# A change to a kernel

A Trainium2 kernel in raw Bass. Each change is traced through the code before it is run; then its result is given, and at the end why.

## The inputs

From the reference program:

~~~python
D_MODEL = 1024
BATCH = 1
SEQ = 256
DEPTH = 1
CHUNK = 64
N_LEFT_CHUNKS = 8
BAND = (N_LEFT_CHUNKS + 1) * CHUNK
D_MIX = D_MODEL
D_ATTN = D_MIX // 2
HEAD_DIM = 64
N_HEADS = D_ATTN // HEAD_DIM
D_POOL = D_MIX - D_ATTN
POOL_WINDOWS = (2, 4, 8, 16)
N_POOL_GROUPS = len(POOL_WINDOWS)
POOL_GROUP_DIM = D_POOL // N_POOL_GROUPS
REL_CLIP = 128
N_REL = 2 * REL_CLIP + 1
D_FF = 2816
D_IN = 3 * D_ATTN + D_POOL
EPS = 1e-6
NEG_INF = -1e30
DEPTH_2 = 2
N_MIXERS = 4
BLOCK_Q = 128
LN_EPS = 1e-5
RMS_EPS = 1e-6
DN_ALPHA = (2 * DEPTH_2) ** 0.25
DN_BETA = (8 * DEPTH_2) ** -0.25
ROPE_THETA = 500000.0
ROPE_FRACTION = 4
FOX_HEADS = 8
FOX_HEAD_DIM = D_MODEL // FOX_HEADS
DSA_HEADS = 8
DSA_HEAD_DIM = D_MODEL // DSA_HEADS
DSA_ROPE_DIM = DSA_HEAD_DIM // ROPE_FRACTION
DSA_NOPE_DIM = DSA_HEAD_DIM - DSA_ROPE_DIM
DSA_KV_RANK = 128
IDX_HEADS = 8
IDX_DIM = 64
IDX_ROPE_DIM = IDX_DIM // ROPE_FRACTION
TOPK_MAX = 256
RWKV_HEAD_DIM = 64
RWKV_HEADS = D_MODEL // RWKV_HEAD_DIM
def setup_inputs(seed=0):
    out = dict(first_inputs(seed))
    for name, value in second_inputs(seed + 1).items():
        if name != "x":
            out[name + "_2"] = value
    return out
def setup_inputs(seed=0):
    import zlib
    import numpy as np
    out = dict(_drawn_inputs(seed))
    spreads = {}
    factors = {'q_norm': 5.716, 'k_norm': 6.284, 'dsa_kv_norm_g_2': 8.0}
    for name, (base, spread) in spreads.items():
        noise = np.random.default_rng([zlib.crc32(name.encode()), seed]).standard_normal(out[name].shape)
        drawn = base * np.exp(spread * noise) if base else spread * noise
        out[name] = jnp.asarray(drawn.astype(out[name].dtype))
    for name, factor in factors.items():
        out[name] = (out[name] * factor).astype(out[name].dtype)
    return out
~~~

## The kernel

This version passes the check below. Parts that the changes do not touch are left out, as marked.

~~~python
from contextlib import ExitStack
import concourse.bass as bass
from concourse import mybir
F32 = mybir.dt.float32
F32R = mybir.dt.float32r
ALU = mybir.AluOpType
ACT = mybir.ActivationFunctionType
AX_X = mybir.AxisListType.X
P = 128
S = 256
NT = S // P
D = 1024
KD = D // P
FF = 2816
BANK = 512
EPS_RMS = 1e-6
EPS_LN = 1e-5
DN_ALPHA = (2 * 2) ** 0.25
BIG = 1e30
LOWEST = -3e38
HALF = KD // 2
# ... lines 22 to 29 left out
C_WIN = C_DN[0] + ND
C_WOUT = C_WIN + 8
# ... lines 32 to 40 left out
C_DG = C_DQ + 4
C_DO = C_DG + 4
N_CHUNKS = C_DO + 4
# ... lines 44 to 46 left out
PIECES = [(0, 1), (1, 1), (2, 2), (4, 2), (6, 2)]
N_PARTS = 2 * (len(PIECES) - 1)
def first_cols(i, c=None):
    k, n = PIECES[i]
    if c is None:
        return slice(2 * k * S, 2 * (k + n) * S)
# ... lines 53 to 64 stand in the diff
SPAN = KEYS[0] + KEYS[1]
SM_GQ, SM_GK, SM_PS, SM_BF, SM_EPS_RMS, SM_EPS_LN, SM_GAIN, SM_N = 0, 1, 2, 6, 14, 15, 16, 48
EY_ID, EY_ONES, EY_N = 0, 128, 256
CS_MASK, CS_MASKM, CS_N = 0, 256, 512
PA_BIAS, PA_BAND, PA_PW, PA_N = 0, 2048, 2048 + 1536, 4096
PB_UK, PB_UV, PB_CA, PB_SA, PB_CI, PB_SI, PB_KVG, PB_LOADED = 0, 768, 1792, 1856, 1920, 1952, 1984, 2112
PB_FOX = 2368
PB_SB, PB_KVT, PB_KIT, PB_KI, PB_KV, PB_KR, PB_WI, PB_KVS = 2368, 2752, 3008, 3264, 3520, 3776, 4032, 4048
def build(nc, a, out):
    ctx = ExitStack()
    with ctx:
        def sb(name, shape, dt=F32):
            return ctx.enter_context(nc.sbuf_tensor(name, shape, dt))
        def sem(name):
            return ctx.enter_context(nc.semaphore(name))
# ... lines 80 to 83 left out
        X = sb("X", [P, NT, D])
        XN = sb("XN", [P, NT, D])
        xt = sb("xt", [P, KD, 2, S], F32R)
        xth, xtl = xt[:, :, 0, :], xt[:, :, 1, :]
# ... lines 88 to 90 left out
        gains = sb("gains", [P, 4, D])
# ... lines 92 to 96 left out
        st = sb("st", [P, 128])
        wf = sb("wf", [P, KD * H2])
        wf_both = sb("wf_both", [P, KD * WF_ROWS], F32R)
        ps = ctx.enter_context(nc.psum_tensor("ps", [P, 8, BANK], F32))
# ... lines 101 to 106 left out
        ss = st[:, 0:2]
        rms = st[:, 2:4]
        rstd = st[:, 4:6]
        bns = st[:, 6:30].rearrange("p (t i c) -> p t i c", t=2, i=2)
        mv = st[:, 30:34].rearrange("p (t c) -> p t c", t=2)
        nmax = st[:, 34:50].rearrange("p (h t) -> p h t", t=2)
        sums = st[:, 50:66].rearrange("p (h t) -> p h t", t=2)
        rinv = st[:, 66:82].rearrange("p (h t) -> p h t", t=2)
# ... lines 115 to 120 stand in the diff
            return v.rearrange(shape, **kw) if shape else v
        h_sb = view(work, 0, NG * S, "p (g s) -> p g s", g=NG)
        gu_sb = view(work, NG * S, 4 * S, "p (b u s) -> p b u s", b=2, u=2)
        ffn_row = view(work, NG * S + 4 * S, S)
        x_turned = view(work, 7700 - KD * S, KD * S, "p (k s) -> p k s", k=KD)
        idle = XN[:, 1, 0:P]
# ... lines 127 to 133 left out
        u_sb = view(work, 2048, 1024, "p (t c) -> p t c", t=NT)
# ... lines 135 to 138 left out
        band = view(par, PA_BAND, 1536, "p (g s) -> p g s", g=4)
# ... lines 140 to 151 left out
        bias2 = gains[:, 1:4, :].rearrange("p a c -> p (a c)").rearrange("p (h k) -> p h k", h=H2)
# ... lines 153 to 198 left out
        hi_ready, lo_ready, chunk_used = sem("hi_ready"), sem("lo_ready"), sem("chunk_used")
# ... lines 200 to 221 left out
        ln_order = sem("ln_order")
        var_ready, std_ready = sem("var_ready"), sem("std_ready")
        kv_sumsq, kv_rms, rope_order = sem("kv_sumsq"), sem("kv_rms"), sem("rope_order")
        kv_ready, kr_ready, ki_ready, misc_copied = sem("kv_ready"), sem("kr_ready"), sem("ki_ready"), sem("misc_copied")
        qi_rest, qi_ready = sem("qi_rest"), sem("qi_ready")
        q_out, q_parts, q_turned, qt_psum, q3_ready = sem("q_out"), sem("q_parts"), sem("q_turned"), sem("qt_psum"), sem("q3_ready")
        kr_spread, k_psum, k3_ready, v_psum = sem("kr_spread"), sem("k_psum"), sem("k3_ready"), sem("v_psum")
        gate_psum, gate_raw = sem("gate_psum"), sem("gate_raw")
        ktr_psum, kit_ready, krt_ready = sem("ktr_psum"), sem("kit_ready"), sem("krt_ready")
# ... lines 231 to 237 stand in the diff
        SCALE3 = (ROPE + NOPE) ** -0.5
        WI_SCALE = DI ** -0.5 * HI ** -0.5
        block = ctx.enter_context(nc.Block())
        @block.sync
        def _(sp):
            def chunk(c, src):
                if c >= RING:
                    sp.wait_ge(lo_ready, c - RING + 1)
                n = src.shape[-1]
                sp.dma_start(raw[:, c % RING, 0:n], src).then_inc(raw_landed[c % RING], 16)
            def gate_up(f, blocks):
                with sp.Fori(*blocks) as j:
                    for i in range(4):
                        slot = (C_GU[f] + i) % RING
                        sp.wait_ge(lo_ready, C_GU[f] + i - RING + 1 + 4 * j)
                        sp.dma_start(raw[:, slot, :], a[f"gu{f}"][bass.ds(4 * j + i, 1)].rearrange("o p n -> p (o n)")).then_inc(raw_landed[slot], 16)
            def x_piece(k):
                sp.dma_start(x_turned[:, k:k + 2, :], a["xt"][k // 2]).then_inc(xt_landed[k // 2], 16)
            def weight_piece(i):
                sp.dma_start(raw_first[:, first_cols(i)], a[f"first{i}"]).then_inc(part_landed[i], 16)
# ... lines 258 to 263 left out
            for c in range(2):
                i = len(PIECES) - 1
                sp.dma_start(raw_first[:, first_cols(i, c)], a[f"first{i}_{c}"]).then_inc(raw_landed[c], 16)
            for i in range(2):
                cols = slice(i * D, (i + 1) * D)
                sp.dma_start(raw[:, 2, cols], a[f"third{i}"]).then_inc(part_landed[len(PIECES) - 1] if i < 1 else raw_landed[2], 16)
            chunk(3, a["gu0"][3])
            for t in range(NT):
                sp.dma_start(X[:, t, :], a["x"][t]).then_inc(x_landed[t], 16)
            sp.dma_start(eye[:, :], a["eye"]).then_inc(eye_landed, 16)
            gate_up(0, (1, 3))
            sp.dma_start(cst[:, :], a["cst"]).then_inc(cst_landed, 16)
            sp.dma_start(par[:, :], a["par1"]).then_inc(par_landed, 16)
            sp.dma_start(wf[:, :], a["wf"]).then_inc(wf_landed, 16)
# ... lines 278 to 288 left out
            sp.dma_start(gains[:, 0, :], a["gains"][0]).then_inc(gain0_landed, 16)
# ... lines 290 to 294 left out
            sp.wait_ge(resid_done, 8)
            sp.dma_start(par[:, 0:PB_LOADED], a["par2"]).then_inc(par2_landed, 16)
# ... lines 297 to 305 left out
            sp.wait_ge(neg_ready[1], 2 * H2)
            for i in range(1, 4):
                sp.dma_start(gains[:, i, :], a["gains"][i]).then_inc(gains_landed, 16)
            sp.wait_ge(x2_ready, 2)
            sp.dma_start(gains[:, 0, :], a["gains"][4]).then_inc(gain4_landed, 16)
# ... lines 311 to 313 left out
                chunk(C_DQ + i, a["dq"][i])
            for i in range(4):
                chunk(C_DG + i, a["dg"][i])
            for i in range(4):
                chunk(C_DO + i, a["do"][i])
            for n in (1, 0, 2, 3):
# ... lines 320 to 327 stand in the diff
        def _(pe):
            def three(o, xh, xl, wh, wl, start, stop):
                pe.matmul(o, xh, wh, start=start, stop=False)
                pe.matmul(o, xh, wl, start=False, stop=False)
                return pe.matmul(o, xl, wh, start=False, stop=stop)
            def both_halves(bank, wh, wl, k, first, last):
                x = xt[:, k, :, :].rearrange("p a s -> p (a s)")
                small = ps[:, bank, S:2 * S], wl, xth[:, k, :]
                if last:
                    pe.matmul(*small, start=False, stop=False)
                    return pe.matmul(ps[:, bank, :], wh, x, start=False, stop=True)
                pe.matmul(ps[:, bank, :], wh, x, start=first, stop=False)
                return pe.matmul(*small, start=False, stop=False)
            def tile_sums(bank, wh, wl, u, ks, middle=None):
                w = [slice(k * S + u * P, k * S + (u + 1) * P) for k in ks]
                def high(i):
                    x = xt[:, ks[i], :, :].rearrange("p a s -> p (a s)")
                    return pe.matmul(ps[:, bank, :], wh[:, w[i]], x, start=ks[i] == 0, stop=ks[i] == KD - 1)
                high(0)
                for i, k in enumerate(ks):
                    pe.matmul(ps[:, bank, S:2 * S], wl[:, w[i]], xth[:, k, :], start=False, stop=False)
                for i in range(1, len(ks)):
                    m = high(i)
                    if middle and i == 2:
                        middle()
                return m
            def pair_sums(banks, wh, wl):
                def high(u, k):
                    x = xt[:, k, :, :].rearrange("p a s -> p (a s)")
                    return pe.matmul(ps[:, banks[u], :], wh[:, k * S + u * P:k * S + (u + 1) * P], x, start=k == 0, stop=k == KD - 1)
                for u in range(2):
                    high(u, 0)
                for u in range(2):
                    for k in range(KD):
                        pe.matmul(ps[:, banks[u], S:2 * S], wl[:, k * S + u * P:k * S + (u + 1) * P], xth[:, k, :], start=False, stop=False)
# ... lines 363 to 382 left out
            def by_tokens(c, k0, kn, cols, banks, first, last, ready=None, end=None):
                wh, wl = take(c)
                def product(k, t):
                    return three(ps[:, banks[t], 0:cols],
                                 xth[:, k0 + k, t * P:(t + 1) * P], xtl[:, k0 + k, t * P:(t + 1) * P],
                                 wh[:, k * cols:(k + 1) * cols], wl[:, k * cols:(k + 1) * cols],
# ... lines 389 to 402 left out
                m.then_inc(chunk_used, 1)
            def rstd_to_row(i, bank):
                pe.wait_ge(eye_landed, 16)
                pe.wait_ge(rstd_ready, i + 2 if i else 1)
                for t in range(NT):
                    m = pe.transpose(ps[:, bank, t * P:(t + 1) * P], rstd[:, t:t + 1].broadcast_to([P, P]), ident)
                m.then_inc(row_psum, 1)
            def turn_gated(i, gate, p):
                pe.wait_ge(a_done[i], 4 * p + 4)
                for k in (2 * p, 2 * p + 1):
                    for t in range(NT):
# ... lines 414 to 423 stand in the diff
                            m = three(ps[:, 2 * nb + t, :],
                                      xth[:, HALF + k, t * P:(t + 1) * P], xtl[:, HALF + k, t * P:(t + 1) * P],
                                      wh[:, k * BANK:(k + 1) * BANK], wl[:, k * BANK:(k + 1) * BANK], False, k == HALF - 1)
                        m.then_inc(chunk_used if t else acc_part, 1)
            def first_product(n, k):
                if k == HALF - 1:
                    rest_of_input(n)
                input_ready(n, k, 2)
            def ffn(f, n):
                def gate_and_up(j, i):
# ... lines 434 to 441 left out
                    wh, wl = whi[:, c % RING, :], wlo[:, c % RING, :]
                    if opening:
                        input_ready(n, 0, HALF)
                        tile_sums(0, wh, wl, 0, range(HALF))
                        rest_of_input(n)
                        tile_sums(1, wh, wl, 1, range(HALF))
                        for k in range(HALF, KD):
                            input_ready(n, k)
                            both_halves(0, wh[:, k * S:k * S + P], wl[:, k * S:k * S + P], k, False, k == KD - 1)
                        m = tile_sums(1, wh, wl, 1, range(HALF, KD))
                    elif in_halves:
                        pe.wait_ge(part_lo, N_PARTS + 1)
                        for u in range(2):
                            tile_sums(2 * i + u, wh, wl, u, range(HALF))
                        pe.wait_ge(lo_ready, 3)
                        for u in range(2):
                            m = tile_sums(2 * i + u, wh, wl, u, range(HALF, KD))
                    elif not static or j or f:
# ... lines 460 to 468 left out
                    m.then_inc(chunk_used, 1)
                def first_pair():
                    for step, (c, i) in enumerate(STEPS):
# ... lines 472 to 491 left out
                        if not whole:
                            for u in range(2):
                                m = high(KD - 1, u)
                            m.then_inc(chunk_used, 1)
# ... lines 496 to 506 left out
                def down(g, t, nb):
                    c = C_DN[f] + g
                    wh, wl = whi[:, c % RING, :], wlo[:, c % RING, :]
# ... lines 510 to 517 left out
                for g in range(ND):
                    pe.wait_ge(ht_lo, ND * f + g + 1)
                    take(C_DN[f] + g)
                    if g < ND - 1:
# ... lines 522 to 524 left out
                        m.then_inc(chunk_used, 1)
# ... lines 526 to 531 left out
                down(ND - 1, 1, 1).then_inc(chunk_used, 1)
# ... lines 533 to 554 left out
            def u_step(k):
                wh, wl = take(C_WIN + 6 + k // HALF)
# ... lines 557 to 559 left out
                if k % HALF == HALF - 1:
                    m.then_inc(chunk_used, 1)
# ... lines 562 to 581 left out
            def values1(pair):
# ... lines 583 to 585 left out
                heads = [(slice(DH1 * i, DH1 * (i + 1)), i, slice(DH1 * (2 * pair + i), DH1 * (2 * pair + i + 1))) for i in range(2)]
# ... lines 587 to 601 left out
            for h in range(H1):
# ... lines 603 to 605 left out
                        values1((h - 3) // 2)
                        turn_rinv((h - 3) // 2)
                    u_step(h + 1)
                else:
                    values1(2)
                    pe.wait_ge(par_landed, 16)
# ... lines 612 to 619 stand in the diff
                if h >= 2:
                    pe.wait_ge(pt_ready[0], h - 1)
                turn_probs(0, h, 6 + h % 2)
            def attention_out(nb, p):
                wh, wl = take(C_WOUT + nb)
                for k in (2 * p, 2 * p + 1):
                    w = slice(k * BANK, (k + 1) * BANK)
                    for t in range(NT):
                        m = three(ps[:, 4 + 2 * nb + t, :], a1h[:, k, t * P:(t + 1) * P], a1l[:, k, t * P:(t + 1) * P], wh[:, w], wl[:, w], k == 0, False)
                if p:
                    m.then_inc(chunk_used, 1)
# ... lines 631 to 663 left out
            for h in range(H2):
                c = C_FQK + h
                wh, wl = take(c)
# ... lines 667 to 671 left out
                pair_sums([4 + 2 * (h % 2), 5 + 2 * (h % 2)], wh, wl).then_inc(chunk_used, 1)
# ... lines 673 to 728 left out
            def one_tile(c, k0, kn, cols, bank, t, first, last, middle=None):
                wh, wl = take(c)
# ... lines 731 to 737 left out
                if t == NT - 1:
                    m.then_inc(chunk_used, 1)
# ... lines 740 to 836 left out
            def gate_share(h):
                t, k0 = h // 4, (h % 4) * 2
                wh, wl = take(C_DG + 2 + k0 // HALF)
                if h == 4:
                    pe.wait_ge(gate_raw, 1)
                for k in (k0, k0 + 1):
                    w = slice((k % HALF) * BANK, (k % HALF + 1) * BANK)
                    m = three(ps[:, 3, :], xth[:, k, t * P:(t + 1) * P], xtl[:, k, t * P:(t + 1) * P], wh[:, w], wl[:, w], k == 0, k == KD - 1)
                if h == 3:
                    m.then_inc(gate_psum, 1)
                if t and k % HALF == HALF - 1:
                    m.then_inc(chunk_used, 1)
# ... lines 849 to 873 left out
                if h >= 1:
                    values3(h - 1)
                if h == H3 - 3:
                    turn_gated(2, gate3, 0)
            pe.wait_ge(neg_ready[2], 2 * H3)
            by_tokens(C_DO, 0, HALF, BANK, [0, 1], True, False, ready=last_probs3)
# ... lines 880 to 886 stand in the diff
                if c >= N_CHUNKS:
                    return
                n = size[c]
                act.wait_ge(raw_landed[c % RING], 16 * (c // RING + 1))
                if c >= RING:
                    act.wait_ge(chunk_used, c - RING + 1)
# ... lines 893 to 895 left out
            def norm(r):
                if r:
                    act.wait_ge(resid_done, 4 * r)
                else:
                    act.wait_ge(chunk_used, 1)
                for t in range(NT):
                    if r == 0:
                        act.wait_ge(x_landed[t], 16)
                    act.activation(XN[:, t, :], X[:, t, :], ACT.Square, accum_out=ss[:, t:t + 1]).then_inc(sumsq_ready, 1)
                act.wait_ge(sumsq_ready, 2 * r + 2)
                act.activation(rms, ss, ACT.Sqrt, bias=eps_rms, scale=1.0 / D).then_inc(rms_ready, 1)
            def input_hi(n, k0, kn=HALF):
                for k in range(k0, k0 + kn):
# ... lines 909 to 914 left out
                    act.activation(xth[:, k, :], src, ACT.Copy, scale=gain).then_inc(xt_hi, 1)
# ... lines 916 to 918 left out
            def ffn(f):
# ... lines 920 to 922 left out
                def cross(j, i):
                    act.wait_ge(chunk_used, C_GU[f] + i + 1 + 4 * j)
# ... lines 925 to 927 left out
                def hidden_hi(g):
                    if g >= HTS:
                        act.wait_ge(chunk_used, C_DN[f] + g - HTS + 1)
# ... lines 931 to 952 left out
                with act.Fori(1, 5) as j:
                    for i in range(4):
# ... lines 955 to 957 left out
                        act.wait_ge(chunk_used, c - RING + 1 + 4 * j)
# ... lines 959 to 974 left out
            def exps(i, h):
                buf = [probs1, probs2, probs3][i]
                for t in range(NT):
                    act.wait_ge(neg_ready[i], 2 * h + t + 1)
                    p = buf[:, h % 2, COL[t]:COL[t] + KEYS[t]]
                    act.activation(p, p, ACT.Exp, bias=nmax[:, h, t:t + 1], scale=-1.0, accum_out=sums[:, h, t:t + 1]).then_inc(exp_done[i], 1)
# ... lines 981 to 1020 left out
            for nb in range(3):
                hi(C_WIN + 2 * nb + RING)
                if nb < 2:
                    act.wait_ge(chunk_used, C_WIN + 2 * nb + 2)
                    for t in range(NT):
                        act.activation(sq[:, nb, t, :], ps[:, 2 * nb + t, :], ACT.Square, scale=rstd[:, t:t + 1]).then_inc(qk_sq, 1)
                if nb == 1:
                    for n in range(2):
                        act.wait_ge(qk_ss, 2 * n + 2)
                        act.activation(qkss[:, n, :, :], qkss[:, n, :, :], ACT.Sqrt, bias=eps_rms, scale=1.0 / DH1).then_inc(qk_rms, 1)
# ... lines 1031 to 1033 left out
            act.wait_ge(chunk_used, C_WIN + 6)
            for t in range(NT):
                act.activation(v1[:, t, :], ps[:, 4 + t, :], ACT.Copy, scale=rstd[:, t:t + 1]).then_inc(v1_ready, 1)
            for b in range(2):
                act.wait_ge(qk1_psum, 3 + b)
                act.activation(k1t[:, 2 * b:2 * b + 2, :].rearrange("p k s -> p (k s)"), ps[:, 6 + b, :], ACT.Copy,
                               scale=sm[:, SM_GK:SM_GK + 1]).then_inc(k1_ready, 1)
            hi(C_WIN + 5 + RING)
            for h in range(H1):
# ... lines 1043 to 1045 left out
                if h == 6:
                    act.wait_ge(chunk_used, C_WIN + 8)
                    act.activation(u_sb[:, 0, :], ps[:, 2, :], ACT.Copy, scale=rstd[:, 0:1]).then_inc(u_ready, 1)
# ... lines 1049 to 1059 left out
            for g in range(4):
                act.wait_ge(y_psum, g // 2 + 1)
                act.activation(xth[:, 4 + g, :], ps[:, 2 + g // 2, (g % 2) * S:(g % 2) * S + S], ACT.Copy,
                               scale=sm[:, SM_PS + g:SM_PS + g + 1]).then_inc(p_hi, 1)
# ... lines 1064 to 1075 left out
            for nb in range(2):
                hi(C_FG + 2 * nb + RING)
                hi(C_FG + 2 * nb + 1 + RING)
                for t in range(NT):
                    act.activation(gate2[:, t, nb * BANK:(nb + 1) * BANK], ps[:, 2 * nb + t, :], ACT.Silu, scale=rstd[:, t:t + 1]).then_inc(gate_ready, 1)
# ... lines 1081 to 1087 left out
            act.activation(fe, fe, ACT.Ln, bias=1.0).then_inc(f_soft, 1)
            load_table(ACT.Exp)
            for h in range(H2):
# ... lines 1091 to 1096 left out
                act.wait_ge(chunk_used, C_FQK + h + 1)
# ... lines 1098 to 1104 left out
            act.activation(v2[:, 0, 0:BANK], ps[:, 2, :], ACT.Copy, scale=rstd[:, 0:1]).then_inc(v_act, 1)
# ... lines 1106 to 1108 left out
            act.wait_ge(chunk_used, C_FV + 4)
            act.activation(v2[:, 0, BANK:D], ps[:, 6, :], ACT.Copy, scale=rstd[:, 0:1]).then_inc(v_act, 1)
# ... lines 1111 to 1114 left out
            def ln_std(r, t):
                act.wait_ge(var_ready, 2 * r + t + 1)
                act.activation(rms[:, t:t + 1], mv[:, t, 1:2], ACT.Sqrt, bias=eps_ln).then_inc(std_ready, 1)
# ... lines 1118 to 1141 left out
            act.activation(kvs[:, 2:4], kvs[:, 0:2], ACT.Sqrt, bias=eps_rms, scale=1.0 / RANK).then_inc(kv_rms, 1)
# ... lines 1143 to 1153 left out
            def queries_out(nb):
                act.wait_ge(chunk_used, C_DQ + 2 * nb + 2)
                for t in range(NT):
                    act.activation(q3n[:, t, nb * BANK:(nb + 1) * BANK], ps[:, 4 + 2 * nb + t, :], ACT.Copy).then_inc(q_out, 1)
            def turned_out(nb):
                for p in (2 * nb, 2 * nb + 1):
                    act.wait_ge(qt_psum, p + 1)
                    act.activation(q3t[:, 2 * p:2 * p + 2, :].rearrange("p h s -> p (h s)"), ps[:, (2 if nb == 0 else 4) + p, :], ACT.Copy, scale=SCALE3).then_inc(q3_ready, 1)
# ... lines 1162 to 1184 left out
            act.wait_ge(chunk_used, C_DG + 2)
# ... lines 1186 to 1201 left out
            for h in range(2, H3):
                if h == 4:
                    act.wait_ge(gate_psum, 1)
                    act.activation(gate3[:, 0, BANK:D], ps[:, 3, :], ACT.Copy).then_inc(gate_raw, 1)
# ... lines 1206 to 1212 left out
            act.activation(gate3[:, 0, BANK:D], gate3[:, 0, BANK:D], ACT.Silu).then_inc(gate_ready, 1)
            act.wait_ge(chunk_used, C_DG + 4)
            act.activation(gate3[:, 1, BANK:D], ps[:, 3, :], ACT.Silu).then_inc(gate_ready, 1)
            hi(C_DG + 3 + RING)
            attn_hi(8, [6, 7], 4)
            load_table(ACT.Sqrt)
            ln_std(1, 0)
            act.wait_ge(last_stats, 2)
            act.activation(X[:, 0, 0:BANK], X[:, 0, 0:BANK], ACT.Identity, bias=neg_mean, scale=rstd[:, 0:1]).then_inc(last_normed, 1)
            ln_std(1, 1)
        @block.gpsimd
        def _(pool):
            def lo(c):
                n = size[c]
                pool.wait_ge(lo_ready, c)
                pool.wait_ge(hi_ready, c + 1)
                pool.tensor_tensor(wlo[:, c % RING, 0:n], raw[:, c % RING, 0:n], whi[:, c % RING, 0:n].bitcast(F32), ALU.subtract).then_inc(lo_ready, 1)
            for c in [C_WOUT + 1, C_WOUT + 2] + list(range(C_FO, C_DQ)):
# ... lines 1231 to 1233 left out
            def rotate_queries(nb):
# ... lines 1235 to 1239 left out
                for t in range(NT):
                    wide = lambda x: x.unsqueeze(1).broadcast_to([P, H3 // 2, x.shape[-1]])
                    pool.tensor_tensor(rope_qa[:, t], q[:, t, :, NOPE:P], wide(cos_a[:, t, :]), ALU.mult).then_inc(q_parts, 1)
                    pool.tensor_tensor(rope_qb[:, t, :, 0:half], q[:, t, :, NOPE + half:P], wide(sin_a[:, t, 0:half]), ALU.mult).then_inc(q_parts, 1)
                    pool.tensor_tensor(rope_qb[:, t, :, half:ROPE], q[:, t, :, NOPE:NOPE + half], wide(sin_a[:, t, half:ROPE]), ALU.mult).then_inc(q_parts, 1)
                pool.wait_ge(q_parts, 6 * nb + 6)
                for t in range(NT):
                    pool.tensor_tensor(q[:, t, :, NOPE:P], rope_qa[:, t], rope_qb[:, t], ALU.add).then_inc(q_turned, 1)
# ... lines 1248 to 1251 left out
            rotate_queries(1)
            pool.wait_ge(gain4_landed, 16)
            pool.wait_ge(gains_landed, 48)
            x = X[:, 0, 0:BANK]
            pool.wait_ge(last_normed, 1)
# ... lines 1257 to 1262 stand in the diff
                if c >= N_CHUNKS:
                    return
                n = size[c]
                dve.wait_ge(hi_ready, c + 1)
                dve.tensor_tensor(wlo[:, c % RING, 0:n], raw[:, c % RING, 0:n], whi[:, c % RING, 0:n].bitcast(F32), ALU.subtract).then_inc(lo_ready, 1)
            def norm(r):
                dve.wait_ge(rms_ready, r + 1)
                dve.reciprocal(rstd, rms).then_inc(rstd_ready, 1)
            def input_lo(n, k0, kn=HALF):
                for k in range(k0, k0 + kn):
# ... lines 1273 to 1275 left out
                    dve.scalar_tensor_tensor(out=xtl[:, k, :], in0=src, scalar=gain, in1=xth[:, k, :].bitcast(F32),
                                             op0=ALU.mult, op1=ALU.subtract).then_inc(xt_lo, 1)
            def residual(acc, t, nb, scale_acc, scale_x):
                x = X[:, t, nb * BANK:(nb + 1) * BANK]
                p = ps[:, acc + 2 * nb + t, :]
                if scale_x == 1.0:
                    i = dve.scalar_tensor_tensor(out=x, in0=p, scalar=scale_acc, in1=x, op0=ALU.mult, op1=ALU.add)
                else:
                    i = dve.scalar_tensor_tensor(out=x, in0=x, scalar=scale_x, in1=p, op0=ALU.mult, op1=ALU.add)
                i.then_inc(resid_done, 1)
            def out_residual():
                for nb in range(2):
# ... lines 1288 to 1291 left out
                    dve.wait_ge(chunk_used, C_WOUT + 3 + nb)
                    residual(4, 1, nb, 1.0, 1.0)
            def ffn(f, parts):
                def sum_halves(j, i):
                    dve.wait_ge(cross_copied, NG * f + i + 1 + 4 * j)
                    g = gu_sb[:, i % 2, :, :]
                    dve.tensor_tensor(g, ps[:, 2 * i:2 * i + 2, 0:S], g, ALU.add).then_inc(gu_read, 1)
                def times_row(j, i):
                    dve.wait_ge(gu_read, NG * f + i + 1 + 4 * j)
                    g = gu_sb[:, i % 2, :, :]
                    dve.tensor_tensor(g, g, ffn_row.unsqueeze(1).broadcast_to([P, 2, S]), ALU.mult).then_inc(gate_scaled, 1)
                def hidden(at, n, b):
                    dve.wait_ge(silu_done, NG * f + n)
                    dve.wait_ge(gate_scaled, NG * f + n)
                    dve.tensor_tensor(h_sb[:, at, :], gu_sb[:, b, 0, :], gu_sb[:, b, 1, :], ALU.mult).then_inc(h_done, 1)
                def hidden_lo(g):
                    dve.wait_ge(ht_hi, ND * f + g + 1)
                    dve.tensor_tensor(htl[:, g % HTS, :], h_sb[:, 2 * g:2 * g + 2, :].rearrange("p g s -> p (g s)"), hth[:, g % HTS, :].bitcast(F32),
                                      ALU.subtract).then_inc(ht_lo, 1)
# ... lines 1311 to 1327 left out
                with dve.Fori(1, 5) as j:
                    for i in range(4):
# ... lines 1330 to 1334 left out
                        dve.tensor_tensor(wlo[:, c % RING, :], raw[:, c % RING, :], whi[:, c % RING, :].bitcast(F32), ALU.subtract).then_inc(lo_ready, 1)
# ... lines 1336 to 1350 left out
                for n, (t, nb) in enumerate(((0, 0), (1, 0), (0, 1), (1, 1))):
                    if n < 3:
                        dve.wait_ge(acc_part, parts + n + 1)
                    else:
                        dve.wait_ge(chunk_used, C_DN[f] + ND)
# ... lines 1356 to 1358 left out
            def masked(i, h, add, bank=0):
# ... lines 1360 to 1363 left out
                for t in range(NT):
                    dve.tensor_tensor_reduce(out=buf[:, h % 2, COL[t]:COL[t] + KEYS[t]], in0=ps[:, bank + h % 2, COL[t]:COL[t] + KEYS[t]], in1=add(t),
                                             scale=-1.0, scalar=-LOWEST, op0=ALU.add, op1=ALU.min, accum_out=nmax[:, h, t:t + 1]).then_inc(neg_ready[i], 1)
# ... lines 1367 to 1372 left out
            def attn_lo(n, banks, k0, hi=xth, rest=xtl):
                for j, b in enumerate(banks):
                    dve.wait_ge(at_hi, n + j + 1)
                    h = hi[:, k0 + 2 * j:k0 + 2 * j + 2, :]
                    dve.tensor_tensor(rest[:, k0 + 2 * j:k0 + 2 * j + 2, :], ps[:, b, :].rearrange("p (k s) -> p k s", k=2), h.bitcast(F32), ALU.subtract).then_inc(at_lo, 1)
            def part_rest(c, cols, part, src):
# ... lines 1379 to 1382 left out
                dve.tensor_tensor(wlo[:, c, cols], src, whi[:, c, cols].bitcast(F32), ALU.subtract).then_inc(lo_ready if part is None else part_lo, 1)
# ... lines 1384 to 1408 left out
            for n in range(2):
                dve.wait_ge(qk_rms, n + 1)
                dve.reciprocal(qkss[:, n, :, :], qkss[:, n, :, :]).then_inc(qk_inv, 1)
                dve.wait_ge(qk_inv, 2 * n + 1)
                dve.tensor_tensor(qkss[:, n, :, :], qkss[:, n, :, :], rstd.unsqueeze(2).broadcast_to([P, NT, H1]), ALU.mult).then_inc(qk_inv, 1)
                dve.wait_ge(qk_inv, 2 * n + 2)
                for t in range(NT):
                    dve.tensor_tensor(qkn[:, n, t, :].rearrange("p (h d) -> p h d", h=H1), ps[:, 2 * n + t, :].rearrange("p (h d) -> p h d", h=H1),
                                      qkss[:, n, t, :].unsqueeze(2).broadcast_to([P, H1, DH1]), ALU.mult).then_inc(qkn_ready, 1)
            lo(C_WIN + 3 + RING)
            lo(C_WIN + 4 + RING)
            for b in range(2):
                dve.wait_ge(qk1_psum, b + 1)
                dve.tensor_scalar(q1t[:, 2 * b:2 * b + 2, :].rearrange("p k s -> p (k s)"), ps[:, b, :], sm[:, SM_GQ:SM_GQ + 1], SCALE1, ALU.mult, ALU.mult).then_inc(q1_ready, 1)
            dve.wait_ge(par_landed, 16)
            def rinv_of(pair):
                dve.wait_ge(exp_done[0], 4 * pair + 4)
                heads = slice(2 * pair, 2 * pair + 2)
                dve.reciprocal(rinv[:, heads, :], sums[:, heads, :]).then_inc(rinv_ready[0], 1)
            def divided(pair):
                dve.wait_ge(pv_psum[0], pair + 1)
                dve.wait_ge(rinv_row, pair + 1)
                dve.tensor_tensor(attn1[:, pair, :], ps[:, pair % 2, 0:S], rinv_rows[:, pair % 2, :], ALU.mult).then_inc(a_done[0], 1)
            def outputs_lo(half):
                dve.wait_ge(at_hi, half + 1)
                k = slice(2 * half, 2 * half + 2)
                dve.tensor_tensor(a1l[:, k, :], attn1[:, k, :], a1h[:, k, :].bitcast(F32), ALU.subtract).then_inc(at_lo, 1)
            for h in range(H1):
                masked(0, h, lambda t: bias1[:, h, P:2 * P] if t == 0 else bias1[:, h, :], SCORES1[h // 2])
                if h == H1 - 1:
                    dve.wait_ge(chunk_used, C_WIN + 8)
                    dve.tensor_scalar(u_sb[:, 1, :], ps[:, 3, :], rstd[:, 1:2], None, ALU.mult).then_inc(u_ready, 1)
# ... lines 1441 to 1454 left out
            for g in range(4):
                dve.wait_ge(p_hi, 2 * (g // 2) + 2)
                dve.scalar_tensor_tensor(out=xtl[:, 4 + g, :], in0=ps[:, 2 + g // 2, (g % 2) * S:(g % 2) * S + S], scalar=sm[:, SM_PS + g:SM_PS + g + 1],
                                         in1=xth[:, 4 + g, :].bitcast(F32), op0=ALU.mult, op1=ALU.subtract).then_inc(p_lo, 1)
# ... lines 1459 to 1470 left out
            dve.tensor_tensor(wf_parts[:, :, WF_LO:WF_ROWS], wf[:, :].rearrange("p (k h) -> p k h", k=KD), wf_parts[:, :, 0:H2].bitcast(F32), ALU.subtract).then_inc(small_lo, 1)
# ... lines 1472 to 1501 left out
            for h in range(H2):
# ... lines 1503 to 1507 left out
                dve.scalar_tensor_tensor(out=q2t[:, h, :], in0=qk_sum[:, h % 2, 0, :], scalar=SCALE2, in1=rstd_row, op0=ALU.mult, op1=ALU.mult).then_inc(qk2_ready, 1)
                dve.tensor_tensor(k2t[:, h, :], qk_sum[:, h % 2, 1, :], rstd_row, ALU.mult).then_inc(qk2_ready, 1)
                if C_FQK + h + RING < C_FO:
                    lo(C_FQK + h + RING)
            def values_out(nb):
                dve.wait_ge(chunk_used, C_FV + 2 * nb + 2)
                dve.tensor_scalar(v2[:, 1, nb * BANK:(nb + 1) * BANK], ps[:, 3 + 4 * nb, :], rstd[:, 1:2], None, ALU.mult).then_inc(v_dve, 1)
# ... lines 1515 to 1519 left out
            for to, of in ((0, P), (2 * P, 2 * P)):
                dve.tensor_tensor(bias2[:, :, to:to + P], bias2[:, :, of:of + P], diagonal_mask, ALU.add).then_inc(f_order, 1)
# ... lines 1522 to 1526 left out
            def gated(i, h, gate, done):
                dve.wait_ge(exp_done[i], 2 * h + 2)
                dve.reciprocal(rinv[:, h, :], sums[:, h, :]).then_inc(rinv_ready[i], 1)
                dve.wait_ge(rinv_ready[i], h + 1)
                dve.wait_ge(done, 2 * (h // 2) + 2)
                for t in range(NT):
                    g = gate[:, t, h * P:(h + 1) * P]
                    dve.scalar_tensor_tensor(out=g, in0=ps[:, 4 + h // 2, (h % 2) * S + t * P:(h % 2) * S + (t + 1) * P], scalar=rinv[:, h, t:t + 1],
                                             in1=g, op0=ALU.mult, op1=ALU.mult).then_inc(a_done[i], 1)
# ... lines 1536 to 1549 left out
            def y_parts_lo(t, half):
                dve.wait_ge(y_hi, 2 * t + half + 1)
                at = (slice(None), slice(half * HALF, (half + 1) * HALF), slice(t * P, (t + 1) * P))
                dve.tensor_tensor(xtl[at], ps[:, 4 + 2 * t + half, :].rearrange("p (k s) -> p k s", k=HALF), xth[at].bitcast(F32), ALU.subtract).then_inc(y_lo, 1)
            def layer_norm(r, c_out, parts, g_slot, b_slot, done):
# ... lines 1555 to 1561 left out
                for t in range(NT):
                    for nb in range(2):
# ... lines 1564 to 1568 left out
                        else:
                            dve.wait_ge(chunk_used, c_out + 3 + nb)
# ... lines 1571 to 1575 left out
                    i.then_inc(ln_order, 1)
                    step += 1
                    dve.wait_ge(ln_order, step)
                    dve.bn_aggr(mv[:, t, :], bns[:, t, :, :].rearrange("p i c -> p (i c)")).then_inc(var_ready, 1)
                    dve.wait_ge(var_ready, 2 * r + t + 1)
                    if r == 1 and t == 0:
                        dve.tensor_scalar(neg_mean, mv[:, 0, 0:1], -1.0, None, ALU.mult).then_inc(last_stats, 1)
                        dve.wait_ge(std_ready, 2 * r + t + 1)
                        dve.reciprocal(rstd[:, 0:1], rms[:, 0:1]).then_inc(last_stats, 1)
                        continue
                    halves = [X[:, t, h * BANK:(h + 1) * BANK] for h in range(2)]
                    def centre(h):
                        dve.scalar_tensor_tensor(out=halves[h], in0=halves[h], scalar=mv[:, t, 0:1], in1=gains[:, g_slot, h * BANK:(h + 1) * BANK],
                                                 op0=ALU.subtract, op1=ALU.mult).then_inc(ln_order, 1)
                    def finish(h):
                        dve.scalar_tensor_tensor(out=halves[h], in0=halves[h], scalar=rstd[:, t:t + 1], in1=gains[:, b_slot, h * BANK:(h + 1) * BANK],
                                                 op0=ALU.mult, op1=ALU.add).then_inc(done, 1)
                    centre(0)
                    dve.wait_ge(std_ready, 2 * r + t + 1)
                    dve.reciprocal(rstd[:, t:t + 1], rms[:, t:t + 1]).then_inc(ln_order, 1)
                    step += 2
                    dve.wait_ge(ln_order, step)
# ... lines 1598 to 1600 left out
                    dve.wait_ge(ln_order, step)
# ... lines 1602 to 1625 left out
            dve.tensor_tensor(uk_lo, uk, uk_hi.bitcast(F32), ALU.subtract).then_inc(small_lo, 1)
            dve.tensor_tensor(uv_lo, uv[:, 0:BANK], uv_hi.bitcast(F32), ALU.subtract).then_inc(small_lo, 1)
            dve.wait_ge(chunk_used, C_DM + 1)
            dve.wait_ge(kv_rms, 1)
            then(dve.reciprocal(kvs[:, 4:6], kvs[:, 2:4]))
            for t in range(NT):
                m = ps[:, t, 0:MISC]
                dve.scalar_tensor_tensor(out=kv[:, t, :], in0=m[:, 0:RANK], scalar=kvs[:, 4 + t:5 + t], in1=kv_gain, op0=ALU.mult, op1=ALU.mult).then_inc(kv_ready, 1)
# ... lines 1634 to 1643 left out
            dve.wait_ge(chunk_used, C_DQI + 2)
# ... lines 1645 to 1652 left out
            dve.tensor_tensor(kvt_lo, kvt, kvt_hi.bitcast(F32), ALU.subtract).then_inc(small_lo, 1)
            def index(h):
                for t in range(NT):
# ... lines 1656 to 1660 left out
                    dve.scalar_tensor_tensor(out=s, in0=relu_sb[:, h % 2, COL[t]:COL[t] + KEYS[t]], scalar=wi[:, t, h:h + 1], in1=base,
                                             op0=ALU.mult, op1=ALU.add).then_inc(isc_done, 1)
            n_topk = [0]
            def both(op):
                for t in range(NT):
                    if n_topk[0] >= NT:
                        dve.wait_ge(topk_order, n_topk[0] - NT + 1)
                    op(t, slice(COL[t], COL[t] + KEYS[t])).then_inc(topk_order, 1)
# ... lines 1669 to 1699 left out
            for h in range(H3):
                if h in (3, 5):
                    lo(C_DO + h // 2 - 1)
# ... lines 1703 to 1712 left out
            lo(C_DO + 2)
            dve.wait_ge(gate_ready, 8)
            for g in (4, 5):
                gated(2, g, gate3, pv_psum[2])
            probs_out(2, H3 - 1, 4)
            for g in (6, 7):
                gated(2, g, gate3, pv_psum[2])
            attn_lo(8, [6, 7], 4)
            lo(C_DO + 3)
# ... lines 1722 to 1728 stand in the diff
                return dve.bn_stats(stats, x)
            def centre(x, c, t):
                dve.scalar_tensor_tensor(out=x, in0=x, scalar=mv[:, t, 0:1], in1=gains[:, 3, c], op0=ALU.subtract, op1=ALU.mult).then_inc(ln_order, 1)
# ... lines 1732 to 1738 stand in the diff
                i = last_residual(0, c, bns[:, 0, nb, :])
            i.then_inc(ln_order, 1)
            dve.wait_ge(ln_order, 9)
            dve.bn_aggr(mv[:, 0, :], bns[:, 0, :, :].rearrange("p i c -> p (i c)")).then_inc(var_ready, 1)
            dve.wait_ge(var_ready, 3)
            dve.wait_ge(std_ready, 3)
            dve.reciprocal(rstd[:, 0:1], rms[:, 0:1]).then_inc(last_stats, 1)
            dve.wait_ge(last_stats, 1)
            dve.tensor_scalar(neg_mean, mv[:, 0, 0:1], rstd[:, 0:1], -1.0, ALU.mult, ALU.mult).then_inc(last_stats, 1)
# ... lines 1748 to 1768 stand in the diff
    import numpy as np
    i = np.arange(P)
    cst = np.zeros((P, CS_N), np.float32)
    eye = np.concatenate([np.eye(P), np.ones((P, P))], axis=1)
    mask = np.zeros((P, 2 * P), np.float32)
    mask[:, P:] = np.where(i[None, :] <= i[:, None], 0.0, -BIG)
# ... lines 1775 to 1777 left out
    band = np.zeros((P, 4, S + P), np.float32)
    for g, w in enumerate((2, 4, 8, 16)):
# ... lines 1780 to 1782 left out
        band[:, g, :S] = m[:P]
        band[:, g, S:] = m[P:, P:]
# ... lines 1785 to 1790 left out
    return eye, cst, band.reshape(P, -1), rope(ROPE), rope(IROPE)
def arrays_of(i):
# ... lines 1793 to 1795 left out
    eye, cst, band, rope_a, rope_i = constants()
# ... lines 1797 to 1833 left out
    bias = i["rel_bias"][0][:, np.clip(dist, -128, 128) + 128].transpose(1, 0, 2).copy()
# ... lines 1835 to 1864 left out
~~~

## The check

Each version is built for the chip and then run in the instruction-level simulator with its race detector on. The run must end, and the outputs must be finite and agree with the reference within bounds. A version can fail by a data race, a semaphore race, a deadlock, NaN or inf, wrong values, a read of memory that it has not written, or a refusal by the build. The simulator fills memory that was never written with NaN and refuses most reads of bytes that still belong to an earlier tile.

## Change 1, to the kernel above

~~~diff
--- before.py
+++ after.py
@@ -53,12 +53,14 @@
     return slice((2 * k + c * n) * S, (2 * k + (c + 1) * n) * S)
 STEPS = [(c, i) for i in range(len(PIECES)) for c in range(2)]
 H1, DH1 = 8, 64
+REACH = P + 16
 H2, DH2 = 8, 128
 H3, ROPE, NOPE, RANK = 8, 32, 96, 128
 HI, DI, IROPE = 8, 64, 16
 MISC = RANK + ROPE + DI + HI
 MISC_KR, MISC_KI, MISC_WI = RANK, RANK + ROPE, RANK + ROPE + DI
 TOPK = min(256, S // 4)
+QUARTER, TO_POOL = BANK // 2, 704
 KEYS = [P, 2 * P]
 COL = [0, P]
 SCORES1 = [4, 0, 4, 4]
@@ -115,6 +117,7 @@
         qkss = st[:, 82:114].rearrange("p (n t h) -> p n t h", n=2, t=2)
         m8 = st[:, 82:98].rearrange("p (t c) -> p t c", t=NT)
         cnt = st[:, 98:100]
+        bns_last = st[:, 82:106].rearrange("p (i c) -> p i c", i=4)
         zero, table, neg_mean = st[:, 120:121], st[:, 121:122], st[:, 122:123]
         def view(mem, at, n, shape=None, /, **kw):
             v = mem[:, at:at + n]
@@ -231,7 +234,7 @@
         qit_psum, qit_ready = sem("qit_psum"), sem("qit_ready")
         idx_psum, relu_ready, isc_done, topk_order = sem("idx_psum"), sem("relu_ready"), sem("isc_done"), sem("topk_order")
         last_stats, last_centred, last_normed, last_scaled = (sem(n) for n in ("last_stats", "last_centred", "last_normed", "last_scaled"))
-        y_by_pool, y_by_dve, y_stored = sem("y_by_pool"), sem("y_by_dve"), sem("y_stored")
+        y_by_pool, y_by_dve, y_stored, last_piece = sem("y_by_pool"), sem("y_by_dve"), sem("y_stored"), sem("last_piece")
         cross_copied = sem("cross_copied")
         SCALE1 = DH1 ** -0.5
         SCALE2 = DH2 ** -0.5
@@ -320,8 +323,8 @@
                 t, half = n // 2, slice(n % 2 * BANK, (n % 2 + 1) * BANK)
                 if n:
                     sp.wait_ge(y_by_dve, n)
-                else:
-                    sp.wait_ge(y_by_pool, 1)
+                if n in (0, 3):
+                    sp.wait_ge(y_by_pool, n // 3 + 1)
                 sp.dma_start(out[t * P:(t + 1) * P, half], X[:, t, half]).then_inc(y_stored, 16)
             sp.wait_ge(y_stored, 16 * 2 * NT)
         @block.tensor
@@ -414,10 +417,19 @@
                         col = (k % 2) * S + t * P
                         m = pe.transpose(ps[:, 4 + p, col:col + P], gate[:, t, k * P:(k + 1) * P], ident)
                 m.then_inc(at_psum, 1)
-            def end_sums(c0, between=None):
+            def end_sums(c0, between=None, pieces=1):
                 for t in range(NT):
                     for nb in range(2):
                         wh, wl = take(c0 + nb)
+                        if t and nb and pieces > 1:
+                            n = BANK // pieces
+                            for i in range(pieces):
+                                for k in range(HALF):
+                                    w = slice(k * BANK + i * n, k * BANK + (i + 1) * n)
+                                    m = three(ps[:, 2 * nb + t, i * n:(i + 1) * n], xth[:, HALF + k, t * P:(t + 1) * P],
+                                              xtl[:, HALF + k, t * P:(t + 1) * P], wh[:, w], wl[:, w], False, i == pieces - 1 and k == HALF - 1)
+                                m.then_inc(last_piece if i < pieces - 1 else chunk_used, 1)
+                            continue
                         for k in range(HALF):
                             if between and t == 1 and nb == 1 and k == 2:
                                 between()
@@ -612,8 +624,8 @@
                     pe.wait_ge(u_ready, 2)
                     for g in range(4):
                         o = ps[:, 2 + g // 2, (g % 2) * S:(g % 2) * S + S]
-                        pe.matmul(o, u_sb[:, 0, g * P:(g + 1) * P], band[:, g, 0:S], start=True, stop=False)
-                        m = pe.matmul(o[:, P:S], u_sb[:, 1, g * P:(g + 1) * P], band[:, g, S:S + P], start=False, stop=True)
+                        pe.matmul(o[:, 0:REACH], u_sb[:, 0, g * P:(g + 1) * P], band[:, g, 0:REACH], start=True, stop=False)
+                        m = pe.matmul(o[:, P:S], u_sb[:, 1, g * P:(g + 1) * P], band[:, g, S:S + P], start=False, stop=True, skip_group_check=True)
                         if g % 2:
                             m.then_inc(d_psum, 1)
                     turn_rinv(2)
@@ -880,7 +892,7 @@
             pe.wait_ge(gate_ready, 8)
             by_tokens(C_DO + 1, 0, HALF, BANK, [2, 3], True, False, ready=last_gated)
             pe.wait_ge(at_lo, 10)
-            end_sums(C_DO + 2)
+            end_sums(C_DO + 2, pieces=2)
         @block.scalar
         def _(act):
             def hi(c):
@@ -1257,6 +1269,12 @@
             pool.tensor_tensor(x, x, gains[:, 3, 0:BANK], ALU.mult).then_inc(last_scaled, 1)
             pool.wait_ge(last_scaled, 1)
             pool.tensor_tensor(x, x, gains[:, 0, 0:BANK], ALU.add).then_inc(y_by_pool, 1)
+            x, c = X[:, 1, TO_POOL:D], slice(TO_POOL, D)
+            pool.wait_ge(var_ready, 4)
+            pool.scalar_tensor_tensor(out=x, in0=x, scalar=mv[:, 1, 0:1], in1=gains[:, 3, c], op0=ALU.subtract, op1=ALU.mult).then_inc(last_scaled, 1)
+            pool.wait_ge(last_stats, 3)
+            pool.wait_ge(last_scaled, 2)
+            pool.scalar_tensor_tensor(out=x, in0=x, scalar=rstd[:, 1:2], in1=gains[:, 0, c], op0=ALU.mult, op1=ALU.add).then_inc(y_by_pool, 1)
         @block.vector
         def _(dve):
             def lo(c):
@@ -1722,7 +1740,7 @@
             dve.wait_ge(gain4_landed, 16)
             def last_residual(t, c, stats):
                 x = X[:, t, c]
-                dve.scalar_tensor_tensor(out=x, in0=x, scalar=DN_ALPHA, in1=ps[:, 2 * (c.start // BANK) + t, :],
+                dve.scalar_tensor_tensor(out=x, in0=x, scalar=DN_ALPHA, in1=ps[:, 2 * (c.start // BANK) + t, c.start % BANK:c.start % BANK + c.stop - c.start],
                                          op0=ALU.mult, op1=ALU.add).then_inc(resid_done, 1)
                 n_last[0] += 1
                 dve.wait_ge(resid_done, 16 + n_last[0])
@@ -1732,7 +1750,7 @@
             def finish(x, c, t):
                 dve.scalar_tensor_tensor(out=x, in0=x, scalar=rstd[:, t:t + 1], in1=gains[:, 0, c], op0=ALU.mult, op1=ALU.add).then_inc(y_by_dve, 1)
             n_last = [0]
-            left, right = slice(0, BANK), slice(BANK, D)
+            left, right, middle = slice(0, BANK), slice(BANK, D), slice(BANK, TO_POOL)
             dve.wait_ge(ln_ready, 4)
             for nb, c in enumerate((left, right)):
                 dve.wait_ge(acc_part, 11 + nb)
@@ -1748,21 +1766,25 @@
             centre(X[:, 0, right], right, 0)
             dve.wait_ge(ln_order, 10)
             finish(X[:, 0, right], right, 0)
-            for nb, c in enumerate((left, right)):
-                dve.wait_ge(chunk_used, C_DO + 3 + nb)
-                i = last_residual(1, c, bns[:, 1, nb, :])
+            for q in range(4):
+                if q == 2:
+                    dve.wait_ge(last_piece, 1)
+                elif q != 1:
+                    dve.wait_ge(chunk_used, C_DO + 3 + q // 2)
+                i = last_residual(1, slice(q * QUARTER, (q + 1) * QUARTER), bns_last[:, q, :])
             i.then_inc(ln_order, 1)
             dve.wait_ge(ln_order, 11)
-            dve.bn_aggr(mv[:, 1, :], bns[:, 1, :, :].rearrange("p i c -> p (i c)")).then_inc(var_ready, 1)
+            dve.bn_aggr(mv[:, 1, :], bns_last.rearrange("p i c -> p (i c)")).then_inc(var_ready, 1)
             dve.wait_ge(var_ready, 4)
             centre(X[:, 1, left], left, 1)
             dve.wait_ge(std_ready, 4)
-            dve.reciprocal(rstd[:, 1:2], rms[:, 1:2]).then_inc(ln_order, 1)
+            dve.reciprocal(rstd[:, 1:2], rms[:, 1:2]).then_inc(last_stats, 1)
+            dve.wait_ge(last_stats, 3)
+            dve.wait_ge(ln_order, 12)
+            finish(X[:, 1, left], left, 1)
+            centre(X[:, 1, middle], middle, 1)
             dve.wait_ge(ln_order, 13)
-            finish(X[:, 1, left], left, 1)
-            centre(X[:, 1, right], right, 1)
-            dve.wait_ge(ln_order, 14)
-            finish(X[:, 1, right], right, 1)
+            finish(X[:, 1, middle], middle, 1)
 size = [SLOT] * C_DM + [KD * MISC] + [SLOT] * (N_CHUNKS - C_DM - 1)
 assert len(size) == N_CHUNKS
 def constants():
~~~

### Trace

1. Hunks in order.
   - `REACH = P + 16` (144), `QUARTER` (256), `TO_POOL` (704): constants.
   - `bns_last`: a new view of `st` columns 82 to 105, over `qkss`, `m8`, `cnt`.
   - `last_piece`: a new semaphore.
   - SP: store n=3 also waits on `y_by_pool`.
   - `end_sums(..., pieces)`: the t=1, nb=1 product into bank 3 is split by columns.
   - Pool matmuls: the first writes 144 columns, the second carries `skip_group_check=True`; banks 2 and 3.
   - The last call becomes `end_sums(C_DO + 2, pieces=2)`.
   - GpSimd: two `scalar_tensor_tensor` on `X[:, 1, 704:1024]`.
   - DVE: `last_residual` slices its bank; the t=1 tail works in quarters and finishes only columns 512 to 703 of the right half.

2. Does the shorter band product lose values? `POOL_WINDOWS` ends at 16. Input token 127 reaches output 142 at most in a causal window, and the second product covers only outputs `P:S` from tokens 128 on. Columns 144 to 255 of the first band are therefore zeros. No term is lost.

3. Does the shortened `start=True` leave columns 144 to 255 undefined? The first matmul for g=0 clears the written bits of all of bank 2 and sets those of columns 0 to 143. The second writes columns 128 to 255: 128 to 143 add, 144 to 255 find a clear bit and overwrite. The Trainium skill's PSUM page states this zero region and this add-or-overwrite rule. For g=1 the start clears the bank again, but g=0 is finished and its data stays; columns 256 to 399 are written, 384 to 399 add, 400 to 511 overwrite. g=2 and g=3 repeat this in bank 3. The consumer's signal `d_psum` still follows the second g of each bank. Closed by the clear bits.

4. Are the split weights indexed correctly? With `n = 256`, i=0 uses `k*512` to `k*512+255` and i=1 uses `k*512+256` to `k*512+511`, for k=0..3. Outputs are bank 3 columns 0:256 and 256:512. All have `start=False`, adding onto `by_tokens(C_DO + 1, ..., [2, 3], True, False)`. Each piece has 12 matmuls. The twelfth of i=0 increments `last_piece`; the last of i=1 increments `chunk_used`, so the total of `chunk_used` is unchanged at C_DO+4. The arithmetic is right.

5. DVE quarter trips.
   - q=0: waits `chunk_used` C_DO+3, which the t=1, nb=0 product raises; reads bank 1 columns 0:256.
   - q=1: no new wait; bank 1 columns 256:512, complete by the same signal.
   - q=2: `dve.wait_ge(last_piece, 1)`; start 512 gives bank 2*1+1 = 3, columns 0:256.
   - q=3: waits C_DO+4; bank 3 columns 256:512.
   The bytes read are finished in every trip.

6. Is bank 3 idle during q=2? After the matmul that raises `last_piece` to 1, PE goes straight into i=1: `take` is not called again and no wait stands between the pieces. Twelve matmuls write bank 3 columns 256:512 on all 128 partitions. DVE, released by `last_piece`, executes `in1=ps[:, 3, 0:256]` on the same partitions. The only signal for the end of i=1 is `chunk_used` C_DO+4, and DVE waits for that only at q=3. Nothing orders the q=2 read against the writes of i=1.

7. Do disjoint columns make this safe? The Trainium skill's PSUM page says that TensorE writing and VectorE reading one bank and quadrant at once raises `PSUM_COLLISION`, disjoint columns included, and returns wrong data. Its rule is to guard by bank and quadrant, not by address. The printed code elsewhere keeps this: `gated` waits `done` for `2 * (h // 2) + 2`, both heads of a bank, before reading either head's columns.

8. Could timing hide the overlap? A 256-column matmul takes about 107 ns back to back when warm, so a piece lasts about 1.3 µs. q=0 and q=1 are four DVE instructions of 256 elements, plausibly 1.5 to 2 µs from C_DO+3. The q=2 read would then start while i=1 is running. Whatever the exact times, the order is absent.

9. DVE counters after that. The last bn_stats raises `ln_order` to 11; `bn_aggr` raises `var_ready` to 4; the left centre makes `ln_order` 12; the reciprocal now makes `last_stats` 3. `finish` left waits for 3 and 12. The middle centre makes 13, and the middle finish waits for it. `resid_done` rises one per quarter and each bn_stats waits for its own value, 19 to 22. Consistent.

10. `bns_last`: four slots of 6 fill 24 columns, all written by the four bn_stats before `bn_aggr`, which starts after `ln_order` 11. The four quarters are equal at 256 elements. Visible names sharing 82 to 105 belong to the QK norm and the top-k, both finished long before. `rinv` ends at 81 and `neg_mean` is at 122. No overlap with live data is seen.

11. GpSimd: operands `X`, `mv`, `gains`, `rstd` are all SBUF, so its lack of a PSUM port does not matter. The Trainium skill does not list `scalar_tensor_tensor` among that engine's examples, nor does it forbid it. `var_ready` 4 follows the writes of `X[:, 1, 512:1024]` and of `mv[:, 1]`. `gains` slots 3 and 0 were waited for by `gains_landed` 48 and `gain4_landed` 16. `last_scaled` goes 1 to 2 and `last_stats` 3 publishes `rstd[:, 1:2]`. DVE touches 512:704 and GpSimd 704:1024, so no bytes are shared.

12. Stores: n=1 waits `y_by_dve` 1, n=0 `y_by_pool` 1, n=2 `y_by_dve` 2, n=3 `y_by_dve` 3 and `y_by_pool` 2 (3//3+1). The finishes supply exactly these counts. There is no circular wait.

13. Weighing: the band product, the counters, the GpSimd tail and the stores all close. One fault remains: the q=2 DVE read of bank 3 is unordered with PE's second piece in that same bank. The uncertainty is whether the detector tracks banks or only bytes; by the hardware rule it is a bank conflict. The forecast is a failure as a data race of the PSUM-bank kind.

Verdict before the run: it fails with a data race (chance of passing: 29 in 100).

### Result

The version was refused by the build.

~~~text
ValueError: I-4596: Engine Pool is invalid for TensorScalarPtr instruction. Must be DVE. A scalar_tensor_tensor runs only on the Vector engine (DVE), and the compiler refuses the program. Use nc.vector.scalar_tensor_tensor
  line 1884, in kernel: build(nc, args, out)
  line 1235, in build: @block.gpsimd
  line 1274, in _: pool.scalar_tensor_tensor(out=x, in0=x, scalar=mv[:, 1, 0:1], in1=gains[:, 3, c], op0=ALU.subtract, op1=ALU.mult).then_inc(last_scaled, 1)
~~~

## Trying a fix

The message refuses `pool.scalar_tensor_tensor` at line 1274: it becomes a TensorScalarPtr instruction, which Pool does not take and only DVE does. The change set this off with two such calls on `X[:, 1, TO_POOL:D]`, the centre and the finish; the build stops at the first, and the second has the same slip. The other printed GpSimd arithmetic uses `tensor_tensor`. A repair can compute the same values on GpSimd without the fused form: subtract the mean, multiply by gain slot 3, multiply by `rstd`, add slot 0. Each step reads what the previous one wrote, so each needs a wait: `last_scaled` goes 1, 2, 3, 4. Moving the columns to DVE would undo the sharing; broadcasting the per-partition column as a second tensor keeps it, as `rotate_queries` already does.

~~~diff
--- before.py
+++ after.py
@@ -1272,8 +1272,12 @@
             x, c = X[:, 1, TO_POOL:D], slice(TO_POOL, D)
             pool.wait_ge(var_ready, 4)
-            pool.scalar_tensor_tensor(out=x, in0=x, scalar=mv[:, 1, 0:1], in1=gains[:, 3, c], op0=ALU.subtract, op1=ALU.mult).then_inc(last_scaled, 1)
+            pool.tensor_tensor(x, x, mv[:, 1, 0:1].broadcast_to([P, D - TO_POOL]), ALU.subtract).then_inc(last_scaled, 1)
+            pool.wait_ge(last_scaled, 2)
+            pool.tensor_tensor(x, x, gains[:, 3, c], ALU.mult).then_inc(last_scaled, 1)
             pool.wait_ge(last_stats, 3)
-            pool.wait_ge(last_scaled, 2)
-            pool.scalar_tensor_tensor(out=x, in0=x, scalar=rstd[:, 1:2], in1=gains[:, 0, c], op0=ALU.mult, op1=ALU.add).then_inc(y_by_pool, 1)
+            pool.wait_ge(last_scaled, 3)
+            pool.tensor_tensor(x, x, rstd[:, 1:2].broadcast_to([P, D - TO_POOL]), ALU.mult).then_inc(last_scaled, 1)
+            pool.wait_ge(last_scaled, 4)
+            pool.tensor_tensor(x, x, gains[:, 0, c], ALU.add).then_inc(y_by_pool, 1)
         @block.vector
         def _(dve):
~~~

Both refused calls become `tensor_tensor`, and the order of operations on each element is unchanged. `last_scaled` rises to 4 with a wait before each dependent step; `y_by_pool` still ends at 2, which store n=3 waits for. The broadcast columns are 320 wide, like `x`. The first fault may have hidden the conflict of steps 6 and 7: the q=2 read of bank 3 beside the second piece. That is the main risk, if the detector follows banks rather than bytes. Chance of passing: 62 in 100.

The patched version stopped with an error in the simulator.

~~~text
RuntimeError: I-1402: start=True matmul into ps clears the has_written bits of its PSUM bank on partitions 0-127 while an accumulation group is still open there (no stop=True yet): that group's next start=False matmul would overwrite its partial sums instead of accumulating
~~~

### A second try, on top of the first

The first fault is gone: the program now builds, and another fault that it hid shows. The message names neither line nor bank. Of the changed lines only the band products are followed by another `start=True` in their bank: g=0 then g=1 in bank 2, g=2 then g=3 in bank 3. Before the change the first matmul opened `0:S` and the second, inside it, closed it. Now the group is `0:REACH`, while the second writes `P:S` past its end with `skip_group_check=True`, so its stop likely goes uncounted. A repair has to close the short group inside its own columns and open another for `REACH:S`, with no check skipped. Steps 6 and 7 name a further fault, the q=2 read of a bank still being written; its wait must cover the second piece.

~~~diff
--- before.py
+++ after.py
@@ -626,5 +626,6 @@
                         o = ps[:, 2 + g // 2, (g % 2) * S:(g % 2) * S + S]
                         pe.matmul(o[:, 0:REACH], u_sb[:, 0, g * P:(g + 1) * P], band[:, g, 0:REACH], start=True, stop=False)
-                        m = pe.matmul(o[:, P:S], u_sb[:, 1, g * P:(g + 1) * P], band[:, g, S:S + P], start=False, stop=True, skip_group_check=True)
+                        pe.matmul(o[:, P:REACH], u_sb[:, 1, g * P:(g + 1) * P], band[:, g, S:S + REACH - P], start=False, stop=True)
+                        m = pe.matmul(o[:, REACH:S], u_sb[:, 1, g * P:(g + 1) * P], band[:, g, S + REACH - P:S + P], start=True, stop=True)
                         if g % 2:
                             m.then_inc(d_psum, 1)
@@ -1774,4 +1775,5 @@
                 if q == 2:
                     dve.wait_ge(last_piece, 1)
+                    dve.wait_ge(chunk_used, C_DO + 4)
                 elif q != 1:
                     dve.wait_ge(chunk_used, C_DO + 3 + q // 2)
~~~

Columns 0 to 143 form one group, closed by a product inside it as in the passing kernel; columns 144 to 255 are one complete matmul. Its start clears bits, not data, and no later product adds to the earlier columns. `d_psum` still follows the last matmul. The added wait keeps DVE off bank 3 until PE ends, giving up the early q=2 read; PE does not depend on it, so no cycle forms. A further hidden fault in the tail remains possible. Chance of passing: 82 in 100.

The patched version passed the check.

The pass confirms that the band products raised I-1402; whether the flag or the group's extent set it off was not tested. The refused calls and the band groups are cured for the check. The added `chunk_used` wait, which no run tested alone, orders DVE after the second piece by the bank rule; the version was not run on a chip. It gives up the early q=2 read, and `dve.wait_ge(last_piece, 1)` is now redundant.

Three sentences of the tries need correction. `rotate_queries` broadcasts rows of `cos_a` and `sin_a` over heads, not one column per partition; it shows only that `tensor_tensor` on GpSimd takes a broadcast operand. The second try's "has to" is too strong, because with the full `0:S` product of the passing kernel the second product also closes its group. Its claim that no later product adds to the earlier columns can be read only in the printed loop, since the lines that raise `y_psum` for the same banks are left out.

## Why change 1 failed

Two rules of the check decide the case. The first comes from the build's message: a `scalar_tensor_tensor` belongs to the Vector engine. Before the change every printed one was issued by `dve`. For the left half of tile 0, ScalarE applies mean and scale, and GpSimd multiplies and adds gains with `tensor_tensor`.

The second comes from the simulator's message: a `start=True` matmul without `skip_group_check=True` may not enter a bank while a group is open there on the same partitions. Before the change the stopping product of each `g` lay inside the columns that its start had opened and carried no `skip_group_check=True`, and the next start found no open group. By the PSUM page that start clears bits and not data, and nothing in the printed loop adds to the earlier columns again, so the finished band sums are not at risk there; here only the checker objects, and the regrouping satisfies the check without changing the sums.

On a chip. The build refuses this version, so no program exists and nothing reaches a chip.

The trace in hindsight. Step 11 met the refused lines and went wrong. It took the lack of a ban for permission and passed on to semaphores with no evidence that GpSimd takes a `scalar_tensor_tensor`, although all other printed `scalar_tensor_tensor` calls are on `dve`.

Step 3 traced the written bits rightly but never looked at `skip_group_check=True`, nor at whether each group is stopped before the next start in its bank. With the first fault repaired, the simulator stopped on a group that was still open at a later start.

Steps 6 and 7 found the bank 3 overlap. Step 13 then called it the one remaining fault and counted the band product and the GpSimd tail as closed, which the runs contradict, so the verdict named a data race where the build refuses. By the PSUM page, the missing order between the q=2 read and the second piece's writes is a real hazard. No run gave the detector's verdict on it: the run of the first try stopped with the group error, and the patched version already waits for `C_DO + 4` at q=2.

Step 8 applied a bf16 rate to F32R operands without support.

To carry over. When a change moves work to GpSimd, check each new instruction kind against that engine before tracing its semaphores: here a `scalar_tensor_tensor` was legal only on the Vector engine, while `tensor_tensor` was accepted on GpSimd. When it changes the columns or flags of an accumulation group, check also that the group is stopped before the next start in that bank on the same partitions.
